# A change to a kernel

A Trainium2 kernel in raw Bass. Each change is traced through the code before it is run; then its result is given, and at the end why.

## The inputs

From the reference program:

~~~python
D_MODEL = 1024
BATCH = 1
SEQ = 256
DEPTH = 2
CHUNK = 64
Q_BLOCK = 128
N_BRANCHES = 3
BRANCH_WIDTH = 512
SB_HEADS = 8
SB_HEAD_DIM = BRANCH_WIDTH // SB_HEADS
CONV_CHANNELS = BRANCH_WIDTH
CONV_WIDTH = 31
GLA_HEADS = 4
GLA_KEY_DIM = BRANCH_WIDTH // 2
GLA_VALUE_DIM = BRANCH_WIDTH
GLA_HEAD_K = GLA_KEY_DIM // GLA_HEADS
GLA_HEAD_V = GLA_VALUE_DIM // GLA_HEADS
GLA_GATE_RANK = 16
GLA_GATE_TAU = 16.0
D_FF = 2816
NORM_EPS = 1e-6
IN_WIDTHS = (
    BRANCH_WIDTH, BRANCH_WIDTH, BRANCH_WIDTH,
    2 * CONV_CHANNELS,
    GLA_KEY_DIM, GLA_KEY_DIM, GLA_VALUE_DIM,
    GLA_VALUE_DIM,
    GLA_GATE_RANK,
    N_BRANCHES * D_MODEL,
)
IN_WIDTH = sum(IN_WIDTHS)
MEM_LEN = 256
HEAD_DIM = 64
LRU_WIDTH = 256
LRU_BLOCKS = 4
LRU_BLOCK = LRU_WIDTH // LRU_BLOCKS
CONV_WIDTH_2 = 4
LRU_C = 8.0
FOX_HEADS = 8
FOX_WIDTH = FOX_HEADS * HEAD_DIM
RET_HEADS = 4
RET_WIDTH = RET_HEADS * HEAD_DIM
MIX_WIDTH = LRU_WIDTH + FOX_WIDTH + RET_WIDTH
IN_WIDTH_2 = sum(SPLIT_SIZES)
def setup_inputs(seed=0):
    out = dict(first_inputs(seed))
    for name, value in second_inputs(seed + 1).items():
        if name != "x":
            out[name + "_2"] = value
    return out
def setup_inputs(seed=0):
    import zlib
    import numpy as np
    out = dict(_drawn_inputs(seed))
    spreads = {}
    factors = {'conv_ln_b': 2.773,
     'gla_b_alpha': 7.75,
     'post_mix_g_2': 4.241,
     'conv_b_2': 3.51,
     'b_rg_2': 8.0,
     'b_ig_2': 8.0,
     'pre_cross_g_2': 4.788,
     'post_cross_g_2': 4.456,
     'mem_norm_g_2': 2.884,
     'pre_ffn_g_2': 3.739,
     'post_ffn_g_2': 5.347}
    for name, (base, spread) in spreads.items():
        noise = np.random.default_rng([zlib.crc32(name.encode()), seed]).standard_normal(out[name].shape)
        drawn = base * np.exp(spread * noise) if base else spread * noise
        out[name] = __import__('jax').numpy.asarray(drawn.astype(out[name].dtype))
    for name, factor in factors.items():
        out[name] = (out[name] * factor).astype(out[name].dtype)
    return out
~~~

## The kernel

This version passes the check below. Parts that the changes do not touch are left out, as marked.

~~~python
from contextlib import ExitStack
import numpy as np
import concourse.bass as bass
from concourse import mybir
F32 = mybir.dt.float32
F32R = mybir.dt.float32r
I32 = mybir.dt.int32
ALU = mybir.AluOpType
ACT = mybir.ActivationFunctionType
AX = mybir.AxisListType
P = 128
DEPTH = 2
# ... lines 13 to 18 left out
NCHUNK = F // FC
RING = 3
AHEAD = 2
PAST = AHEAD + 1
# ... lines 23 to 33 left out
U_FFN = 3 * NCHUNK
U_MIX_A = 1 + 2 * 8 + 2 * 6 + 6 + 4
U_LAYER_A = 2 * U_FFN + U_MIX_A
U_MIX_B = 1 + 2 * 6 + 8 + 4 + 8
U_LAYER_B = U_MIX_B + U_FFN
assert U_MIX_A % RING == 0 and U_MIX_B % RING == 0 and U_FFN % RING == 0
UNITS = DEPTH * (U_LAYER_A + U_LAYER_B)
# ... lines 41 to 81 left out
PACK_B = {"conv_w": (0, 8), "conv_b": (8, 2), "b_r": (10, 2), "b_i": (12, 2), "lam": (14, 2), "fox_b": (16, 8),
# ... lines 83 to 106 left out
def _program(ctx, nc, d, out, counted):
    def sb(name, shape, dt=F32):
        return ctx.enter_context(nc.sbuf_tensor(name, shape, dt))
    def sem(name):
        return ctx.enter_context(nc.semaphore(name))
    S = Signals(sem, counted)
    done, after = S.done, S.after
    ps = ctx.enter_context(nc.psum_tensor("ps", [P, 8, 512], F32))
    x = sb("x", [P, TT, D])
    raw = sb("raw", [P, RING, 2048])
    w_hi = sb("w_hi", [P, RING, 2048], F32R)
    w_lo = sb("w_lo", [P, RING, 2048], F32R)
# ... lines 119 to 233 left out
    raw_landed = [sem(f"raw_landed{i}") for i in range(RING)]
    high_ready, low_ready, unit_done = sem("high_ready"), sem("low_ready"), sem("unit_done")
    pre_loaded, post_loaded, pack_loaded = sem("pre_gain_loaded"), sem("post_gain_loaded"), sem("pack_loaded")
    ident_loaded, x_loaded = sem("ident_loaded"), [sem(f"x_loaded{t}") for t in range(TT)]
# ... lines 238 to 246 left out
    CREDIT = RING
    class Layer:
        def __init__(self, block, l):
            self.l = l
            self.b = block == "B"
            self.unit0 = l * U_LAYER_B + DEPTH * U_LAYER_A if self.b else l * U_LAYER_A
            self.turn0 = l * (U_LAYER_B // RING) + DEPTH * U_LAYER_A // RING if self.b else l * (U_LAYER_A // RING)
            self.sub0 = l * 3 + 3 * DEPTH if self.b else l * 3
        def done_units(self, k):
            return self.unit0 + (k + 1 + CREDIT)
        def turn(self, k):
            return self.turn0 + (k // RING + 1)
        def ffn(self, n):
            return self.l + 2 * DEPTH if self.b else self.l * 2 + n
        def sub(self, j, per, n):
            return self.sub0 * per + (per * j + n)
    class Chunk(Layer):
        def __init__(self, L, c):
            self.l, self.b, self.sub0 = L.l, L.b, L.sub0
            self.unit0 = L.unit0 + (c - 2) * RING
            self.turn0 = L.turn0 + (c - 2)
    def cross_bank(g):
        return 2 * g if g < 2 else 2 + g
    block = ctx.enter_context(nc.Block())
    @block.sync
    def _(sp):
        def unit(L, k, halves):
            sp.wait_ge(low_ready, L.unit0 + (k + 1))
            sp.sem_inc(raw_free, 1)
            for dst, src in halves:
                sp.dma_start(dst, src).then_inc(raw_landed[k % RING], 16)
        def rows(w, l, k0, n, c0, width):
            return w[bass.ds(l, 1), k0:k0 + n * P, c0:c0 + width].rearrange("o (k p) n -> p (o k) n", p=P)
        def square(L, k, w, k0, c0):
            dst = raw[:, k % RING, :].rearrange("p (k n) -> p k n", k=4)
            unit(L, k, [(dst[:, 2 * i:2 * i + 2, :], rows(w, L.l, k0 + 2 * P * i, 2, c0, 512)) for i in range(2)])
        def narrow(L, k, w, c0, width):
            dst = raw[:, k % RING, 0:KD * width].rearrange("p (k n) -> p k n", k=KD)
            unit(L, k, [(dst[:, 4 * i:4 * i + 4, :], rows(w, L.l, 512 * i, 4, c0, width)) for i in range(2)])
        def gate_up(L, k, kh, wg, wu, c):
            dst = raw[:, k % RING, :].rearrange("p (k g n) -> p k g n", k=4, g=2)
# ... lines 288 to 292 left out
        def down(L, k, wd, c):
            dst = raw[:, k % RING, :].rearrange("p (k n) -> p k n", k=2)
            src = wd[bass.ds(L.l, 1), bass.ds(c * FC, FC), :].rearrange("o (k p) n -> p (o k) n", p=P)
            unit(L, k, [(dst[:, i:i + 1, :], src[:, i:i + 1, :]) for i in range(2)])
        def ffn(L, k0, wg, wu, wd):
            for kh in range(2):
                gate_up(L, k0 + kh, kh, wg, wu, 0)
# ... lines 300 to 303 left out
            chunk(1, k0 + 2)
            with sp.Fori(2, NCHUNK - 1) as c:
                chunk(c, k0 + 5, Chunk(L, c))
            chunk(NCHUNK - 1, k0 + U_FFN - 4)
            down(L, k0 + U_FFN - 1, wd, NCHUNK - 1)
        with sp.Fori(0, DEPTH) as l:
            L = Layer("A", l)
            ffn(L, 0, d["ffn1_w_gate"], d["ffn1_w_up"], d["ffn1_w_down"])
            k = U_FFN
# ... lines 313 to 331 left out
            assert k == U_FFN + U_MIX_A
            ffn(L, k, d["ffn2_w_gate"], d["ffn2_w_up"], d["ffn2_w_down"])
        with sp.Fori(0, DEPTH) as l:
            L = Layer("B", l)
# ... lines 336 to 349 left out
                for kh in range(2):
                    for half in range(2):
                        square(L, k, d[name], 512 * kh, 512 * half)
                        k += 1
            assert k == U_MIX_B
            ffn(L, k, d["w_gate_2"], d["w_up_2"], d["w_down_2"])
        last = Layer("B", DEPTH)
        for k in range(PAST):
            dst = raw[:, k, :].rearrange("p (k n) -> p k n", k=4)
            src = d["w_co_2"][DEPTH - 1, 0:512, 0:512].rearrange("(k p) n -> p k n", p=P)
            unit(last, k, [(dst[:, 2 * i:2 * i + 2, :], src[:, 2 * i:2 * i + 2, :]) for i in range(2)])
        for t in range(TT):
            sp.wait_ge(x_ready, 2 * 6 * DEPTH + t + 1)
            sp.dma_start(out[0, t * P:(t + 1) * P, :], x[:, t, :]).then_inc(stored, 16)
        sp.wait_ge(stored, 16 * TT)
    @block.gpsimd
    def _(pool):
# ... lines 367 to 382 stand in the diff
            hi, lo = left
            parts = [view(w[:, slot, :]) for w in (w_hi, w_lo)]
            passes = ((hi, 0), (hi, 1), (lo, 0))
            for t in range(TT):
                for half in range(halves):
                    for i, k in enumerate(tiles):
                        if before:
                            before(t, half * len(tiles) + i)
                        for n, (act, part) in enumerate(passes):
                            w = parts[part][:, i, :]
                            if halves > 1:
                                w = w[:, 512 * half:512 * half + 512]
# ... lines 395 to 400 left out
        def weights(L, k):
            pe.wait_ge(low_ready, L.done_units(k))
# ... lines 403 to 415 left out
        def square(L, k, left, first, bank, start, stop, before=None, mark=None):
            weights(L, k)
            products(left, range(first, first + 4), k % RING, by4, bank, start, stop, before, 1,
# ... lines 419 to 425 left out
        def rows_lead(L, j, before=lambda t, i: None):
# ... lines 427 to 441 left out
        def ffn(L, n, j, k0):
# ... lines 443 to 445 left out
            def gate_up(M, k):
                for kh in range(2):
                    square(M, k + kh, hT, 4 * kh, mid, kh == 0, kh == 1)
# ... lines 449 to 455 left out
            def down(M, k, c, start, before=None, left=bT, tiles=(KD, KD + 1), mark=None):
                weights(M, k)
                pe.wait_ge(gT_ready, f * NCHUNK + (c + 1))
                products(left, tiles, k % RING, by2, acc, start, mark is not None, before, 2, mark).then_inc(unit_done, 1)
            banks_free(L, j, 0)
            square(L, k0, hT, 0, early, True, False, rows_follow(L, j))
            square(L, k0 + 1, hT, 4, early, False, True, left_ready(L, j, 1))
            square(L, k0 + 2, hT, 0, mid, True, False)
# ... lines 464 to 467 left out
            square(L, k0 + 3, hT, 4, mid, False, True)
            if n:
                pe.wait_ge(*after("memory_low", "t1k1", L.l))
            down(L, k0 + 4, 0, True)
            with pe.Fori(2, NCHUNK - 1) as c:
                M = Chunk(L, c)
                hidden(c - 1)
                gate_up(M, k0 + 5)
                down(M, k0 + 7, c - 1, False)
            end, c = k0 + U_FFN - 1, NCHUNK - 1
            hidden(c - 1)
            gate_up(L, end - 3)
            down(L, end - 1, c - 1, False, first(lambda t: hidden(c) if t else None))
            down(L, end, c, False, rows_lead(L, j + 1), hT, (0, 1), lambda t: (ffn_out, 1))
# ... lines 482 to 484 left out
        def narrow(L, k, width, j):
            weights(L, k)
            pe.wait_ge(hT_ready, L.sub(j, 4, 4))
            view = lambda w: w[:, k % RING, 0:KD * width].rearrange("p (k n) -> p k n", k=KD)
            passes = ((hT_hi, view(w_hi)), (hT_hi, view(w_lo)), (hT_lo, view(w_hi)))
# ... lines 490 to 519 left out
        def gla_updates(l):
# ... lines 521 to 523 left out
            pe.sem_inc(pe_free, 1)
# ... lines 525 to 535 left out
        def gla_reads(l):
            pe.wait_ge(*after("gla_state", "last", l))
            pe.sem_inc(pe_free, 1)
# ... lines 539 to 614 left out
        def mixer_a(L):
            l, k = L.l, U_FFN
# ... lines 617 to 620 left out
            for n, name in enumerate(evicted):
                if n < 2:
                    banks_free(L, 1, n)
                else:
                    prev = evicted[n - 2]
                    pe.wait_ge(*after(f"{prev.split('_')[0]}_in", prev.split("_")[1], l))
# ... lines 627 to 635 left out
            for i, b in enumerate(A_SECTIONS):
                for half in range(2):
                    if i:
                        pe.wait_ge(*after("merge", f"branch{i - 1}_{half}", l))
# ... lines 640 to 654 left out
                for half in range(2):
                    pe.wait_ge(*after("gates", f"gate{i}_{half}", l))
# ... lines 657 to 673 left out
            for kh in range(2):
                for half in range(2):
                    square(L, k, hT, 4 * kh, lambda t, _, half=half: ps[:, 2 * t + half, :], kh == 0, kh == 1,
# ... lines 677 to 690 left out
        def fox_forget(l):
            pe.wait_ge(*after("fox_gate", "copied", l))
            pe.sem_inc(pe_free, 1)
# ... lines 694 to 802 left out
        def mixer_b(L):
# ... lines 804 to 806 left out
            read = [("fox_in", "q"), ("fox_in", "k"), ("lru_in", "xy"), ("fox_in", "v"), ("ret_in", "qk"),
                    ("ret_in", "g"), ("memory_in", "v0"), ("memory_in", "v1"), ("memory_in", "k0"), ("memory_in", "k1")]
# ... lines 809 to 835 left out
            acc = lambda half: (lambda t, _: ps[:, 2 * t + half, :])
# ... lines 837 to 852 left out
        def cross(L):
            l, k = L.l, 25
            acc = lambda half: (lambda t, _: ps[:, 2 * t + half, :])
# ... lines 856 to 918 left out
        nc.tensor.sem_inc(unit_done, CREDIT)
        pe.wait_ge(ident_loaded, 16)
        for kh in range(2):
            norm_turn(Layer("A", 0), 0, 0, kh)
        with pe.Fori(0, DEPTH) as l:
            L = Layer("A", l)
            ffn(L, 0, 0, 0)
            mixer_a(L)
            ffn(L, 1, 2, U_FFN + U_MIX_A)
        with pe.Fori(0, DEPTH) as l:
            L = Layer("B", l)
# ... lines 930 to 932 left out
        for kh in range(2):
            norm_turn(Layer("B", DEPTH), 0, 1, kh)
    @block.scalar
    def _(act):
        def high(L, k):
            slot = k % RING
            act.wait_ge(raw_landed[slot], L.turn(k) * 32)
            act.wait_ge(unit_done, L.unit0 + (k + 1))
            nc.scalar.activation(w_hi[:, slot, :], raw[:, slot, :], ACT.Copy).then_inc(high_ready, 1)
# ... lines 942 to 969 left out
        def norm_out(L, j, last, complete, half):
            m = 4.0 if half else 1.0
            def over(t):
                act.wait_ge(rstd_out_ready, L.sub(j, 2, t + 1))
                nc.scalar.activation(rows_of(L)[:, t, :].rearrange("p (h n) -> p h n", h=2), ps[:, 2 * t:2 * t + 2, :],
                                     ACT.Copy, scale=rstd_out[:, t:t + 1]).then_inc(out_copied, 1)
            def squares(t, h):
                act.wait_ge(*complete(t, h))
                if t:
                    act.wait_ge(sq_out, L.sub(j, 4, h + 1))
                nc.scalar.activation(pairbuf[:, 512 * h:512 * h + 512], ps[:, 2 * t + h, :], ACT.Square,
                                     accum_out=ss_out[:, 2 * t + h:2 * t + h + 1]).then_inc(sq_out, 1)
            def root_mean(t):
                act.wait_ge(sq_out, L.sub(j, 4, 2 * t + 2))
                act.wait_ge(sq_bias, L.sub(j, 2, t + 1))
                nc.scalar.activation(std_out[:, t:t + 1], ss_out[:, 2 * t + 1:2 * t + 2], ACT.Sqrt,
                                     bias=bias_out[:, t:t + 1], scale=m / D).then_inc(std_out_ready, 1)
            squares(0, 0)
            squares(0, 1)
            root_mean(0)
            squares(1, 0)
            over(0)
            turned(L, j + 1, 0, 0)
            squares(1, 1)
            root_mean(1)
            turned(L, j + 1, 0, 1)
            over(1)
            turned(L, j + 1, 1, 0)
            high(L, last + PAST)
            turned(L, j + 1, 1, 1)
        def ffn(L, n, j, k0):
            f = L.ffn(n)
            def silu(M, k, c, bank=6):
                multiplied(M, k)
# ... lines 1004 to 1010 left out
            def chunk(M, k, c):
                hidden(c - 1)
                high(M, k + AHEAD)
                high(M, k + 1 + AHEAD)
                silu(M, k + 1, c)
                high(M, k + 2 + AHEAD)
            if n:
                memory_std(L.l)
            high(L, k0 + 1 + AHEAD)
            norm_in(L, j)
            rms_ready(L, j)
            silu(L, k0 + 1, 0, 0)
            high(L, k0 + 2 + AHEAD)
# ... lines 1024 to 1026 left out
            high(L, k0 + 3 + AHEAD)
            silu(L, k0 + 3, 1)
            high(L, k0 + 4 + AHEAD)
            with act.Fori(2, NCHUNK - 1) as c:
                chunk(Chunk(L, c), k0 + 5, c)
            end, c = k0 + U_FFN - 1, NCHUNK - 1
            hidden(c - 1)
            high(L, end - 3 + AHEAD)
            high(L, end - 2 + AHEAD)
            silu(L, end - 2, c)
            high(L, end - 1 + AHEAD)
            hidden(c, hT_hi[:, 0:2, :])
            root(L, j)
            high(L, end + AHEAD)
            norm_out(L, j, end, lambda t, h: (unit_done, L.done_units(end)) if t and h else (ffn_out, f * 3 + (2 * t + h + 1)),
# ... lines 1042 to 1044 left out
        def rows(dst, src, stage, step, func=ACT.Copy):
            for t in range(TT):
                last = nc.scalar.activation(dst[:, t, :], src[:, t, :], func, scale=rstd_in[:, t:t + 1])
            last.then_inc(*done(stage, step))
# ... lines 1049 to 1102 left out
        def conv_out(l):
# ... lines 1104 to 1108 left out
            multiplied_gla = U_FFN + 17 + 5
            act.wait_ge(unit_done, Layer("A", l).done_units(multiplied_gla))
# ... lines 1111 to 1117 left out
        def mixer_a(L):
            l, k = L.l, U_FFN + 1
# ... lines 1120 to 1123 left out
            for n, name in enumerate(A_CHUNKS):
                high(L, k + AHEAD)
# ... lines 1126 to 1143 left out
                high(L, k + 1 + AHEAD)
# ... lines 1145 to 1152 left out
            for i, b in enumerate(A_SECTIONS):
                for half in range(2):
                    for kh in range(2):
                        high(L, k + AHEAD)
# ... lines 1157 to 1159 left out
                        if kh:
                            multiplied(L, k)
                            if i:
                                act.wait_ge(*after("merge", f"branch{i - 1}_{half}", l))
                            rows(sg[:, half, :, :], chunk_rows(half), "gates", f"gate{i}_{half}", ACT.Sigmoid)
# ... lines 1165 to 1169 left out
                for half in range(2):
                    high(L, k + AHEAD)
# ... lines 1172 to 1174 left out
            for n in range(4):
                high(L, k + AHEAD)
# ... lines 1177 to 1182 left out
            norm_out(L, 1, k - 1, mixed(L, k - 1, "mix_a_out"), False)
# ... lines 1184 to 1276 left out
        def mixer_b(L):
# ... lines 1278 to 1286 left out
            for n in range(6):
                if n != 1:
                    high(L, k + AHEAD)
# ... lines 1290 to 1296 left out
                high(L, k + 1 + AHEAD)
                if n == 0:
                    high(L, k + 2 + AHEAD)
# ... lines 1300 to 1314 left out
            for n in range(4):
                name = ("v0", "v1", "k0", "k1")[n]
                dst = (vm, km)[n // 2][:, :, (n % 2) * 512:(n % 2) * 512 + 512]
                for kh in range(2):
                    high(L, k + kh + AHEAD)
                    steps[2 * n + kh]()
                multiplied(L, k + 1)
                if name == "k0":
# ... lines 1323 to 1325 left out
            for n in range(4):
                high(L, k + AHEAD)
# ... lines 1328 to 1336 left out
            norm_out(L, 0, k - 1, mixed(L, k - 1, "mix_b_out"), False)
        def cross(L):
            l, k = L.l, 25
            for n in range(4):
# ... lines 1341 to 1343 left out
                if n:
                    high(L, k + AHEAD)
# ... lines 1346 to 1349 left out
            def q(t, first, last, step):
                cols = slice(512 * first, 512 * last)
                copy(cq[:, t, cols].rearrange("p (h n) -> p h n", n=512), ps[:, 2 * t + first:2 * t + last, :], "cross_in",
# ... lines 1353 to 1377 left out
            high(L, k + AHEAD)
# ... lines 1379 to 1383 left out
            for n in range(1, 4):
                high(L, k + AHEAD)
# ... lines 1386 to 1391 left out
            norm_out(L, 1, k - 1, mixed(L, k - 1, "cross_half"), False)
        act.dma_start(const[:, 0:P], d["const"][:, 0:P]).then_inc(ident_loaded, 16)
        for t in range(TT):
            act.dma_start(x[:, t, :], d["x"][0, t * P:(t + 1) * P, :]).then_inc(x_loaded[t], 16)
            if t == 0:
                gain(pre_g, 0, 0, pre_loaded)
        nc.scalar.sem_inc(out_copied, TT)
# ... lines 1399 to 1401 left out
        for t in range(TT):
            act.wait_ge(raw_landed[t], 32)
            nc.scalar.activation(w_hi[:, t, :], raw[:, t, :], ACT.Copy).then_inc(high_ready, 1)
            if t:
                rope()
            for kh in range(2):
                turned(Layer("A", 0), 0, t, kh)
        high(Layer("A", 0), AHEAD)
        for at, end in ((P, at), (at + width, CONST_ARRAY.shape[1])):
            act.dma_start(const[:, at:end], d["const"][:, at:end]).then_inc(const_loaded, 16)
        with act.Fori(0, DEPTH) as l:
            L = Layer("A", l)
            ffn(L, 0, 0, 0)
            mixer_a(L)
            ffn(L, 1, 2, U_FFN + U_MIX_A)
        with act.Fori(0, DEPTH) as l:
            L = Layer("B", l)
            mixer_b(L)
            cross(L)
            ffn(L, 0, 2, U_MIX_B)
        act.wait_ge(pre_loaded, 16 * (6 * DEPTH + 1))
    @block.vector
    def _(dve):
        V = nc.vector
        def flat(w):
# ... lines 1427 to 1432 stand in the diff
                V.reciprocal(rstd_in[:, t:t + 1], std_in[:, t:t + 1]).then_inc(rstd_ready, 1)
            dve.wait_ge(rstd_ready, L.sub(j, 2, TT))
        def prepare(L, j):
            dve.wait_ge(post_loaded, L.sub(j, 16, 16))
            dve.wait_ge(pre_loaded, L.sub(j, 16, 32))
            V.tensor_tensor(both_b if L.b else both_a, post_g[:, :], pre_g[:, :], ALU.mult).then_inc(prepared, 1)
            for t in range(TT):
                dve.wait_ge(x_ready, L.sub(j, 2, t + 1))
                V.tensor_tensor(x_pre[:, t, :], x[:, t, :], pre_g[:, :], ALU.mult).then_inc(prepared, 1)
        def low(L, j, t, kh):
            dve.wait_ge(hT_hi_ready, L.sub(j, 4, 2 * t + kh + 1))
# ... lines 1444 to 1450 stand in the diff
            for t in range(TT):
                for h in range(2):
                    dve.wait_ge(sq_out, L.sub(j, 4, 2 * t + h + 1))
                    if h == 0:
                        V.tensor_scalar(bias_out[:, t:t + 1], ss_out[:, 2 * t:2 * t + 1], m / D, m * EPS, ALU.mult,
                                        ALU.add).then_inc(sq_bias, 1)
                    cols = slice(512 * h, 512 * h + 512)
                    V.tensor_tensor(xn[:, t, cols], ps[:, 2 * t + h, :], both_g[:, cols], ALU.mult).then_inc(weighted, 1)
                    if (t, h) == (1, 0):
                        low(L, j + 1, 0, 0)
                dve.wait_ge(std_out_ready, L.sub(j, 2, t + 1))
                V.reciprocal(rstd_out[:, t:t + 1], std_out[:, t:t + 1]).then_inc(rstd_out_ready, 1)
                dve.wait_ge(rstd_out_ready, L.sub(j, 2, t + 1))
                for kh in range(2):
                    cols = slice(512 * kh, 512 * kh + 512)
                    dve.wait_ge(weighted, L.sub(j, 4, 2 * t + kh + 1))
                    V.scalar_tensor_tensor(xn[:, t, cols], xn[:, t, cols], rstd_out[:, t:t + 1], x_pre[:, t, cols], ALU.mult,
                                           ALU.add).then_inc(h_ready, 1)
            for t, kh in ((0, 1), (1, 0), (1, 1)):
                low(L, j + 1, t, kh)
            for t in range(TT):
                dve.wait_ge(out_copied, L.sub(j, 2, 2 + t + 1))
# ... lines 1473 to 1478 stand in the diff
                dve.wait_ge(silu_ready, f * NCHUNK + (c + 1))
                for t in range(TT):
                    up = V.scalar_tensor_tensor(hid[:, t, :], ps[:, bank + t, FC:2 * FC], rstd_in[:, t:t + 1], sil[:, t, :],
                                                ALU.mult, ALU.mult)
                up.then_inc(hid_ready, 1)
            def hidden_low(c, hi=bT_hi[:, KD:KD + 2, :], lo=bT_lo[:, KD:KD + 2, :]):
# ... lines 1485 to 1506 stand in the diff
            l = L.l
            multiplied(L, k)
            V.tensor_copy(lrT[0:RANK, :], ps[0:RANK, 6, 0:T]).then_inc(*done("gla_rank", "turned"))
        def gla_logits(l):
            dve.wait_ge(*after("gla_alpha", "logits", l))
            for t in range(TT):
                s = slice(t * T, (t + 1) * T)
                V.scalar_tensor_tensor(nla[:, s], ps[:, 7, s], rstd_in[:, t:t + 1], packed(PACK_A, "b_alpha"), ALU.mult,
                                       ALU.add).then_inc(*done("gla_keep", "logits" if t else "logits0"))
        def gla_keep(l):
            dve.wait_ge(*after("gla_soft", "abs", l))
            V.tensor_scalar(nla, nla, -1.0, 0.0, ALU.mult, ALU.max).then_inc(*done("gla_keep", "max"))
# ... lines 1519 to 1528 left out
        def gla_states(l):
            dve.wait_ge(*after("gla_updates", "updates", l))
            dve.wait_ge(*after("gla_exp", "chunk", l))
            for n in range(4):
                for c in range(2):
                    t, half = n // 2, n % 2
                    update = ps[:, 6 + half, (2 * c + t) * P:(2 * c + t + 1) * P]
                    step = "last" if (n, c) == (3, 1) else f"n{n}c{c}"
# ... lines 1537 to 1560 left out
        def gla_low(l):
            for c in range(4):
                dve.wait_ge(*after("gla_out_high", f"out{c | 1}", l))
                V.scalar_tensor_tensor(bT_lo[:, c, :], two(6)[:, c, :], packed(PACK_A, "gla_g")[:, c:c + 1],
                                       flat(bT_hi[:, c, :]), ALU.mult, ALU.subtract).then_inc(
                    *done("gla_out_low", "out" if c == 3 else f"out{c}"))
# ... lines 1567 to 1573 left out
        def conv_taps(l, first, last):
            w = packed(PACK_A, "conv_w").rearrange("p (c w) -> p c w", c=4)
            for i in range(first, min(last, CW - 1) + 1):
                for c in range(4):
# ... lines 1578 to 1581 left out
                    else:
                        dve.wait_ge(*after("conv_taps", f"tap{i - 1}_{c}", l))
                        V.scalar_tensor_tensor(conv_y[:, c, :], src, w[:, c, i:i + 1], conv_y[:, c, :], ALU.mult,
                                               ALU.add).then_inc(*done("conv_taps", f"tap{i}_{c}"))
        def conv_centre(l):
# ... lines 1587 to 1591 left out
            for t in range(TT):
                V.tensor_scalar(conv_n[:, t, :], ps[:, 6 + t, :], cmu[:, t:t + 1], None,
                                ALU.subtract).then_inc(*done("conv_norm", f"centred{t}"))
# ... lines 1595 to 1601 left out
        def conv_low(l):
            dve.wait_ge(*after("conv_out", "high", l))
            V.tensor_tensor(bT_lo[:, 0:4, :], conv_y, flat(bT_hi[:, 0:4, :]), ALU.subtract).then_inc(*done("conv_out_low", "out"))
# ... lines 1605 to 1618 left out
        def sb_exponent(l, c):
# ... lines 1620 to 1622 left out
            V.tensor_tensor(z, z, ps[:, 6:8, 0:384], ALU.subtract).then_inc(*done("sb_keep", f"exponent{c}"))
        def sb_low(l, c):
            dve.wait_ge(*after("sb_out_high", f"out{c}", l))
            tiles = lambda w: w[:, 4 + c, :].rearrange("p (t n) -> p t n", t=TT)
            V.tensor_tensor(tiles(bT_lo), ps[:, 6:8, 384:512], flat(tiles(bT_hi)),
                            ALU.subtract).then_inc(*done("sb_out_low", f"out{c}"))
        def merge(L, k, i, half):
            l = L.l
            multiplied(L, k)
            dve.wait_ge(*after("gates", f"gate{i}_{half}", l))
            out_, rows = merged[:, :, half * 512:half * 512 + 512], sg[:, half, :, :]
            if i == 0:
                V.tensor_tensor(out_, rows, ps[:, 2 * half:2 * half + 2, :], ALU.mult).then_inc(*done("merge", f"branch{i}_{half}"))
                return
            V.tensor_tensor(rows, rows, ps[:, 2 * half:2 * half + 2, :], ALU.mult).then_inc(*done("merge", f"gated{i}_{half}"))
            dve.wait_ge(*after("merge", f"gated{i}_{half}", l))
            V.tensor_tensor(out_, out_, rows, ALU.add).then_inc(*done("merge", f"branch{i}_{half}"))
        def merged_low(l, kh):
            for t in range(TT):
                dve.wait_ge(*after("merged_high", f"k{kh}t{t}", l))
                tiles = (slice(None), slice(4 * kh, 4 * kh + 4), slice(t * P, (t + 1) * P))
                V.tensor_tensor(hT_lo[tiles], ps[:, 4 + 2 * kh + t, :].rearrange("p (c n) -> p c n", c=4),
# ... lines 1645 to 1672 stand in the diff
                    merged_low(l, 0)
                if m >= 4:
                    merge(L, k + n, i, m - 4)
                if n % 2 == 0 and 2 <= n <= 8:
                    sb_low(l, n // 2 - 1)
                if n % 2 == 0 and n < 8:
                    sb_keep(l, n // 2)
                if n % 2 == 1 and n < 8:
                    sb_exponent(l, n // 2)
                if n < 11:
                    some_taps()
                if n == 12:
                    conv_centre(l)
                    conv_normed(l)
# ... lines 1687 to 1694 stand in the diff
                V.reciprocal(rstd_mem[:, t:t + 1], std_mem[:, t:t + 1]).then_inc(*done("memory_rows", f"rstd{t}"))
                dve.wait_ge(*after("memory_rows", f"rstd{t}", l))
                V.scalar_tensor_tensor(mem_rows[:, t, :], mem_rows[:, t, :], rstd_mem[:, t:t + 1], mem_g, ALU.mult,
                                       ALU.mult).then_inc(*done("memory_rows", f"normed{t}"))
        def memory_low(l):
            for t in range(TT):
                for kh in range(2):
                    dve.wait_ge(*after("memory_high", f"t{t}k{kh}", l))
                    tiles = (slice(None), slice(4 * kh, 4 * kh + 4), slice(t * P, (t + 1) * P))
                    V.tensor_tensor(bT_lo[tiles], ps[:, 2 * t + kh, :].rearrange("p (c n) -> p c n", c=4),
                                    flat(bT_hi[tiles]), ALU.subtract).then_inc(*done("memory_low", f"t{t}k{kh}"))
        def rope_angles():
# ... lines 1707 to 1714 left out
            for name, table, quarter in (("sin", sin, 0.0), ("cos", cos, 0.25)):
                ROUND = 1.5 * 2 ** 23
                steps = [
                    lambda: V.tensor_scalar(WHOLE, ANGLE, 1.0 / (2 * np.pi), quarter, ALU.mult, ALU.add),
                    lambda: V.tensor_scalar(WHOLE, WHOLE, ROUND, None, ALU.add),
                    lambda: V.tensor_scalar(WHOLE, WHOLE, ROUND, None, ALU.subtract),
                    lambda: V.scalar_tensor_tensor(table, WHOLE, -TURN[0], ANGLE, ALU.mult, ALU.add),
                    lambda: V.scalar_tensor_tensor(table, WHOLE, -TURN[1], table, ALU.mult, ALU.add),
                    lambda: V.scalar_tensor_tensor(table, WHOLE, -TURN[2], table, ALU.mult, ALU.add),
                    lambda: V.tensor_scalar(table, table, quarter * 2 * np.pi, PI_BELOW, ALU.add, ALU.min),
                    lambda: V.tensor_scalar(table, table, -PI_BELOW, None, ALU.max)]
                for n, step in enumerate(steps):
                    label = name if n == len(steps) - 1 else f"{name}{n}"
                    step().then_inc(*done("rope_angles", label))
                    dve.wait_ge(*after("rope_angles", label, 0))
        def fox_gate(L):
# ... lines 1731 to 1741 stand in the diff
        def fox_sums(l):
            dve.wait_ge(*after("fox_decay", "sums", l))
            V.tensor_copy(fcum.rearrange("p t h -> p (t h)"), ps[:, 7, 0:16]).then_inc(*done("fox_gate", "sums"))
            V.tensor_copy(fcT[0:8, :], ps[0:8, 7, 128:384]).then_inc(*done("fox_gate", "rows0"))
            V.tensor_copy(fcT[64:72, :], ps[64:72, 7, 128:384]).then_inc(*done("fox_gate", "rows"))
        def lru_lambda(l):
            e, s, s2, acc = lru_t, lru_c, stat[:, 100:102], stat[:, 102:104]
            def then(ins, step):
                ins.then_inc(*done("lru_lambda", step))
                dve.wait_ge(*after("lru_lambda", step, l))
            then(V.tensor_scalar(lsp, packed(PACK_B, "lam"), -1.0, 0.0, ALU.mult, ALU.max), "max")
            dve.wait_ge(*after("lru_act", "lambda", l))
# ... lines 1754 to 1761 left out
            then(V.tensor_tensor(acc, acc, s, ALU.mult), "half")
            then(V.scalar_tensor_tensor(lsp, acc, 2.0, lsp, ALU.mult, ALU.add), "softplus")
            then(V.tensor_scalar(lsp, lsp, -LRU_C, None, ALU.mult), "scaled")
        def lru_conv(l):
# ... lines 1766 to 1770 left out
            for i in range(CW2):
                for c in range(2):
# ... lines 1773 to 1776 left out
                    else:
                        dve.wait_ge(*after("lru_conv", f"tap{i - 1}_{c}", l))
                        V.scalar_tensor_tensor(dst, src, w[:, c, i:i + 1], dst, ALU.mult,
                                               ALU.add).then_inc(*done("lru_conv", f"tap{i}_{c}"))
# ... lines 1781 to 1805 left out
        def lru_low(l):
            dve.wait_ge(*after("lru_act", "high", l))
            V.tensor_tensor(hT_lo[:, 0:2, :], lru[0].rearrange("p (c t) -> p c t", c=2), flat(hT_hi[:, 0:2, :]),
                            ALU.subtract).then_inc(*done("lru_low", "out"))
        def fox_rows(l, g):
# ... lines 1811 to 1814 left out
            for i in range(2):
                for e in range(2):
                    b, h = 2 * i + e, 2 * (2 * (g % 2) + i) + e
                    src, decay = ps[:, 6 + e, i * T:i * T + n], fcum[:, t, h:h + 1]
                    label = f"rows{g}" if b == 3 else f"rows{g}_{b}"
                    if t:
                        V.tensor_scalar(fl[:, b, 0:P], src[:, 0:P], decay, None, ALU.add).then_inc(
                            *done("fox_rows", f"early{g}_{b}"))
# ... lines 1823 to 1828 left out
        def fox_weights(l, g):
# ... lines 1830 to 1833 left out
            for b in range(4):
                V.tensor_scalar(fl[:, b, 0:n], fl[:, b, 0:n], frd[:, b:b + 1], None, ALU.mult).then_inc(
                    *done("fox_rows", f"weights{g}" if b == 3 else f"weights{g}_{b}"))
        def fox_low(l, g):
# ... lines 1838 to 1840 left out
            V.tensor_tensor(hT_lo[tiles], ps[:, 4, 0:256].rearrange("p (c t) -> p c t", c=2), flat(hT_hi[tiles]),
                            ALU.subtract).then_inc(*done("fox_out_low", f"out{g}"))
        def ret_rope(l):
# ... lines 1844 to 1847 left out
            for t in range(TT):
                wave = {"c": cos[:, 32 * t:32 * t + 32].unsqueeze(1).broadcast_to([P, 8, 32]),
                        "s": sin[:, 32 * t:32 * t + 32].unsqueeze(1).broadcast_to([P, 8, 32])}
                for u, (same, other, op) in enumerate((("c", "s", ALU.subtract), ("c", "s", ALU.add))):
# ... lines 1852 to 1870 left out
        def ret_norm(l):
# ... lines 1872 to 1878 left out
            V.tensor_tensor(y, ps[:, 6, :].rearrange("p (h v) -> p h v", h=8),
                            rstat3.unsqueeze(2).broadcast_to([P, 8, 64]), ALU.subtract).then_inc(*done("ret_norm", "centred"))
# ... lines 1881 to 1884 left out
        def ret_gated(l):
            dve.wait_ge(*after("ret_std", "std", l))
            V.reciprocal(rstat3, rstat2).then_inc(*done("ret_norm", "over"))
            dve.wait_ge(*after("ret_in", "g", l))
            V.tensor_tensor(ry_f, ry_f, rg_f, ALU.mult).then_inc(*done("ret_norm", "with_g"))
            dve.wait_ge(*after("ret_norm", "with_g", l))
            y = ry_f.rearrange("p (h v) -> p h v", h=8)
            V.tensor_tensor(y, y, rstat3.unsqueeze(2).broadcast_to([P, 8, 64]), ALU.mult).then_inc(*done("ret_norm", "gated"))
        def ret_low(l):
            dve.wait_ge(*after("ret_out_high", "out", l))
            V.tensor_tensor(hT_lo[:, 6:8, :], ps[:, 6, :].rearrange("p (c t) -> p c t", c=2), flat(hT_hi[:, 6:8, :]),
                            ALU.subtract).then_inc(*done("ret_out_low", "out"))
# ... lines 1897 to 1936 stand in the diff
                V.tensor_reduce(m, ps[:, 2 * (g % 2) + g // 2, :].rearrange("p (h n) -> p h n", h=2), AX.X,
                                ALU.max).then_inc(*done("cross_max", f"top{g}"))
                dve.wait_ge(*after("cross_max", f"top{g}", l))
                V.tensor_scalar(m, m, -1.0, None, ALU.mult).then_inc(*done("cross_max", f"max{g}"))
            def weights(g):
                dve.wait_ge(*after("cross_exp", f"g{g}h1", l))
                V.reciprocal(crd[:, 2 * g:2 * g + 2], cden[:, 2 * g:2 * g + 2]).then_inc(*done("cross_rows", f"over{g}"))
                dve.wait_ge(*after("cross_rows", f"over{g}", l))
                for i in range(2):
                    w = cp[g % 2][:, 2 * (g // 2) + i, :]
                    V.tensor_scalar(w, w, crd[:, 2 * g + i:2 * g + i + 1], None,
                                    ALU.mult).then_inc(*done("cross_rows", f"weights{g}" if i else f"weights{g}_0"))
            def out_low(g):
                t, half = g % 2, g // 2
                dve.wait_ge(*after("cross_out_high", f"out{g}", l))
                tiles = (slice(None), slice(4 * half, 4 * half + 4), slice(t * P, (t + 1) * P))
                V.tensor_tensor(hT_lo[tiles], ps[:, cross_bank(g), :].rearrange("p (c n) -> p c n", c=4),
                                flat(hT_hi[tiles]), ALU.subtract).then_inc(*done("cross_out_low", f"out{g}"))
            top(0)
            top(1)
            weights(0)
            top(2)
            weights(1)
# ... lines 1960 to 1969 stand in the diff
        for t in range(TT):
            dve.wait_ge(x_loaded[t], 16)
            for kh in range(2):
                cols = slice(512 * kh, 512 * kh + 512)
                V.tensor_tensor(xn[:, t, cols], x[:, t, cols], pre_g[:, cols], ALU.mult).then_inc(h_ready, 1)
            if t:
# ... lines 1976 to 1981 stand in the diff
            L = Layer("A", l)
            ffn(L, 0, 0, 0)
            mixer_a(L)
            ffn(L, 1, 2, U_FFN + U_MIX_A)
        with dve.Fori(0, DEPTH) as l:
            L = Layer("B", l)
            mixer_b(L)
            cross(L)
            ffn(L, 0, 2, U_MIX_B)
        dve.wait_ge(hT_ready, 4 * (6 * DEPTH + 1))
    return S.seen
TURN = (6.28125, 0.0019350051879882812, 2 * np.pi - 6.28125 - 0.0019350051879882812)
# ... lines 1994 to 1996 left out
def _layout(inputs):
# ... lines 1998 to 2019 left out
    for l in range(DEPTH):
# ... lines 2021 to 2029 left out
        for name, source in (("w_r", "w_rg_2"), ("w_i", "w_ig_2")):
            at, _ = PACK_B[name]
# ... lines 2032 to 2036 left out
def kernel(**inputs):
# ... lines 2038 to 2041 left out
    for _ in range(2):
# ... lines 2043 to 2049 left out
~~~

## The check

Each version is built for the chip and then run in the instruction-level simulator with its race detector on. The run must end, and the outputs must be finite and agree with the reference within bounds. A version can fail by a data race, a semaphore race, a deadlock, NaN or inf, wrong values, a read of memory that it has not written, or a refusal by the build. The simulator fills memory that was never written with NaN and refuses most reads of bytes that still belong to an earlier tile.

## Change 1, to the kernel above

~~~diff
--- before.py
+++ after.py
@@ -367,16 +367,6 @@
         nc.gpsimd.sem_inc(low_ready, 1)
         pool.wait_ge(x_loaded[0], 16)
         nc.gpsimd.sem_inc(low_ready, CREDIT - 1)
-        total = UNITS + PAST
-        def low(slot, u):
-            pool.wait_ge(high_ready, u + 1)
-            nc.gpsimd.tensor_tensor(w_lo[:, slot, :], raw[:, slot, :], w_hi[:, slot, :].bitcast(F32),
-                                    ALU.subtract).then_inc(low_ready, 1)
-        with pool.Fori(0, total // RING) as r:
-            for slot in range(RING):
-                low(slot, r * RING + slot)
-        for slot in range(total % RING):
-            low(slot, total - total % RING + slot)
     @block.tensor
     def _(pe):
         def products(left, tiles, slot, view, bank, start, stop, before=None, halves=1, mark=None):
@@ -1427,6 +1417,10 @@
             return w.bitcast(F32)
         def multiplied(L, k):
             dve.wait_ge(unit_done, L.done_units(k))
+        def weight_low(L, k):
+            slot = k % RING
+            dve.wait_ge(high_ready, L.unit0 + (k + 1))
+            V.tensor_tensor(w_lo[:, slot, :], raw[:, slot, :], flat(w_hi[:, slot, :]), ALU.subtract).then_inc(low_ready, 1)
         def norm_in(L, j):
             for t in range(TT):
                 dve.wait_ge(std_ready, L.sub(j, 2, t + 1))
@@ -1444,7 +1438,7 @@
             tiles = (slice(None), slice(4 * kh, 4 * kh + 4), slice(t * P, (t + 1) * P))
             V.tensor_tensor(hT_lo[tiles], ps[:, 6 - 2 * t + kh, :].rearrange("p (c n) -> p c n", c=4),
                             flat(hT_hi[tiles]), ALU.subtract).then_inc(hT_ready, 1)
-        def norm_out(L, j, half):
+        def norm_out(L, j, last, half):
             m = 4.0 if half else 1.0
             rows, both_g = (out_b, both_b) if L.b else (out_a, both_a)
             dve.wait_ge(prepared, L.sub(j, 3, 3))
@@ -1473,6 +1467,7 @@
                 V.tensor_tensor(rows[:, t, :], rows[:, t, :], post_g[:, :], ALU.mult).then_inc(scaled, 1)
                 dve.wait_ge(scaled, L.sub(j, 2, t + 1))
                 V.tensor_tensor(x[:, t, :], x[:, t, :], rows[:, t, :], ALU.add).then_inc(x_ready, 1)
+            weight_low(L, last + PAST)
         def ffn(L, n, j, k0):
             f = L.ffn(n)
             def hidden(c, bank=6):
@@ -1485,22 +1480,35 @@
                 dve.wait_ge(gT_hi_ready, f * NCHUNK + (c + 1))
                 V.tensor_tensor(lo, ps[:, 4, :].rearrange("p (i t) -> p i t", i=2), flat(hi),
                                 ALU.subtract).then_inc(gT_ready, 1)
+            weight_low(L, k0 + 1 + AHEAD)
             norm_in(L, j)
             if n:
                 memory_rows(L.l)
             hidden(0, 0)
+            weight_low(L, k0 + 2 + AHEAD)
             hidden_low(0)
             if n:
                 memory_low(L.l)
+            weight_low(L, k0 + 3 + AHEAD)
             hidden(1)
+            weight_low(L, k0 + 4 + AHEAD)
             prepare(L, j)
             with dve.Fori(2, NCHUNK - 1) as c:
+                M, k = Chunk(L, c), k0 + 5
                 hidden_low(c - 1)
+                weight_low(M, k + AHEAD)
+                weight_low(M, k + 1 + AHEAD)
                 hidden(c)
+                weight_low(M, k + 2 + AHEAD)
+            end = k0 + U_FFN - 1
             hidden_low(NCHUNK - 2)
+            weight_low(L, end - 3 + AHEAD)
+            weight_low(L, end - 2 + AHEAD)
             hidden(NCHUNK - 1)
+            weight_low(L, end - 1 + AHEAD)
             hidden_low(NCHUNK - 1, hT_hi[:, 0:2, :], hT_lo[:, 0:2, :])
-            norm_out(L, j, not L.b)
+            weight_low(L, end + AHEAD)
+            norm_out(L, j, end, not L.b)
         def two(bank):
             return ps[:, bank:bank + 2, :].rearrange("p b (c t) -> p (b c) t", c=2)
         def gla_rank_rows(L, k):
@@ -1645,28 +1653,45 @@
                                 flat(hT_hi[tiles]), ALU.subtract).then_inc(*done("merged_low", f"k{kh}t{t}"))
         def mixer_a(L):
             l, k = L.l, U_FFN
+            weight_low(L, k + 3)
             norm_in(L, 1)
             gla_rank_rows(L, k + 1)
+            weight_low(L, k + 4)
+            weight_low(L, k + 5)
             gla_logits(l)
+            weight_low(L, k + 6)
+            weight_low(L, k + 7)
             gla_keep(l)
+            weight_low(L, k + 8)
+            weight_low(L, k + 9)
             gla_keys(l)
+            weight_low(L, k + 10)
             gla_states(l)
+            weight_low(L, k + 11)
+            weight_low(L, k + 12)
             conv_glu(l)
             gla_rows(l)
+            weight_low(L, k + 13)
             gla_gated(l)
+            weight_low(L, k + 14)
             conv_in(l)
             taps = [0]
             def some_taps():
                 conv_taps(l, taps[0], taps[0] + 1)
                 taps[0] += 2
+            for n in range(2):
+                weight_low(L, k + 15 + n)
+                some_taps()
+            weight_low(L, k + 17)
+            gla_low(l)
+            some_taps()
+            weight_low(L, k + 18)
             for _ in range(2):
-                some_taps()
-            gla_low(l)
-            for _ in range(3):
                 some_taps()
             k += 17
             for n in range(18):
                 i, m = n // 6, n % 6
+                weight_low(L, k + n + AHEAD)
                 if n == 15:
                     conv_low(l)
                 if n == 17:
@@ -1687,8 +1712,12 @@
                 if n == 13:
                     prepare(L, 1)
             assert taps[0] >= CW
+            k += 18
+            weight_low(L, k + AHEAD)
             merged_low(l, 1)
-            norm_out(L, 1, False)
+            for n in range(1, 4):
+                weight_low(L, k + n + AHEAD)
+            norm_out(L, 1, k + 3, False)
         def memory_rows(l):
             for t in range(TT):
                 dve.wait_ge(*after("memory_std", f"std{t}", l))
@@ -1731,11 +1760,13 @@
             l = L.l
             multiplied(L, 1)
             V.tensor_copy(fcT[0:8, :], ps[0:8, 6, 0:T]).then_inc(*done("fox_gate", "copied"))
+            weight_low(L, 4)
             dve.wait_ge(*after("fox_forget", "turned", l))
             dve.wait_ge(pack_loaded, l * 16 + (16 * DEPTH + 16))
             for t in range(TT):
                 V.scalar_tensor_tensor(flog[:, t, :], ps[:, 6, T + t * 8:T + t * 8 + 8], rstd_in[:, t:t + 1], packed(PACK_B, "fox_b"),
                                        ALU.mult, ALU.add).then_inc(*done("fox_gate", "logits" if t else "logits0"))
+            weight_low(L, 5)
             dve.wait_ge(*after("fox_soft", "ln", l))
             z = flog.rearrange("p t h -> p (t h)")
             V.scalar_tensor_tensor(z, z, 0.0, ftmp, ALU.min, ALU.subtract).then_inc(*done("fox_gate", "log"))
@@ -1897,40 +1928,63 @@
         def mixer_b(L):
             l = L.l
             V.memset(lxT[:, :, 0:PAD2], 0.0).then_inc(*done("lru_turn", "pad"))
+            weight_low(L, 3)
             norm_in(L, 0)
             fox_gate(L)
+            weight_low(L, 6)
             fox_sums(l)
+            weight_low(L, 7)
             lru_lambda(l)
+            for k in (8, 9, 10, 11):
+                weight_low(L, k)
             lru_conv(l)
             fox_rows(l, 0)
+            weight_low(L, 12)
             fox_weights(l, 0)
+            weight_low(L, 13)
             ret_rope(l)
             fox_rows(l, 1)
+            weight_low(L, 14)
             lru_log(l)
+            weight_low(L, 15)
             ret_turned(l)
             fox_weights(l, 1)
+            weight_low(L, 16)
             lru_square(l)
             fox_low(l, 0)
             ret_scores(l, 0)
+            weight_low(L, 17)
             ret_scores(l, 1)
             lru_scan(l)
+            weight_low(L, 18)
             fox_low(l, 1)
             fox_rows(l, 2)
             fox_weights(l, 2)
+            weight_low(L, 19)
             lru_low(l)
+            weight_low(L, 20)
             fox_rows(l, 3)
             fox_weights(l, 3)
+            weight_low(L, 21)
             fox_low(l, 2)
             ret_norm(l)
+            weight_low(L, 22)
             ret_gated(l)
+            weight_low(L, 23)
             ret_low(l)
             fox_low(l, 3)
+            weight_low(L, 24)
             prepare(L, 0)
+            weight_low(L, 25)
+            weight_low(L, 26)
             dve.wait_ge(*after("memory_keys", "k1", l))
-            norm_out(L, 0, False)
+            norm_out(L, 0, 24, False)
         def cross(L):
             l = L.l
+            weight_low(L, 28)
             norm_in(L, 1)
+            weight_low(L, 29)
+            weight_low(L, 30)
             def top(g):
                 dve.wait_ge(*after("cross_logits", f"logits{g}", l))
                 m = cmax[:, 2 * g:2 * g + 2]
@@ -1960,10 +2014,14 @@
             top(3)
             weights(2)
             weights(3)
+            weight_low(L, 31)
             for g in range(4):
                 out_low(g)
+            for k in (32, 33):
+                weight_low(L, k)
             prepare(L, 1)
-            norm_out(L, 1, False)
+            weight_low(L, 34)
+            norm_out(L, 1, 32, False)
         V.memset(uT[:, :, 0:CPAD], 0.0).then_inc(*done("start", "pad"))
         dve.wait_ge(*after("start", "pad", 0))
         dve.wait_ge(pre_loaded, 16)
@@ -1976,6 +2034,8 @@
                 rope_angles()
             for kh in range(2):
                 low(Layer("A", 0), 0, t, kh)
+            weight_low(Layer("A", 0), t)
+        weight_low(Layer("A", 0), AHEAD)
         V.sem_inc(x_ready, TT)
         dve.wait_ge(const_loaded, 16 * 4)
         with dve.Fori(0, DEPTH) as l:
~~~

### Trace

**Step 1. Hunks in order.**
- gpsimd block: removes the `low` loop (wait `high_ready` u+1, write `w_lo`, increment `low_ready`). Two credits stay, `sem_inc(low_ready, 1)` and `sem_inc(low_ready, CREDIT - 1)`.
- vector: adds `weight_low` (reads `raw`, `w_hi`; writes `w_lo`; waits `high_ready`; increments `low_ready`).
- `norm_out`: new parameter `last`, and `weight_low(L, last + PAST)` at its end.
- `ffn`: lows of k0+3 to end+2, and the new argument.
- `mixer_a`: lows of k+3 to k+40; taps regrouped.
- `fox_gate`: lows 4 and 5.
- `mixer_b`: lows 3 and 6 to 26. `cross`: lows 28 to 34.
- prologue: lows 0, 1, 2.

**Step 2. Is every unit lowered once, in order?** Prologue: 0, 1, 2. `ffn`: k0+3, +4, +5, +6. The loop has `k = k0 + 5` and three units per trip: c=2 gives k0+7, 8, 9, c=3 gives k0+10, 11, 12, and c=NCHUNK-2 ends at k0+3·NCHUNK-3 = end-2. Then come end-1, end, end+1, end+2, and end+3 from `norm_out`, so k0+3 to k0+U_FFN+2.
`mixer_a`, relative to U_FFN: 3; 4, 5; 6, 7; 8, 9; 10; 11, 12; 13; 14; 15, 16; 17; 18; the n loop with k=17 gives 19 to 36; k=35 gives 37, then 38, 39, 40; `norm_out(L, 1, k + 3)` gives 38+3 = 41. U_MIX_A = 1+16+12+6+4 = 39, so the next ffn starts at 39+3 = 42. Contiguous.
`mixer_b`: 3; 4, 5; 6; 7; 8 to 11; 12 to 26; 24+3 = 27. `cross`: 28; 29, 30; 31; 32, 33; 34; 32+3 = 35. U_MIX_B = 1+12+8+4+8 = 33, and ffn starts at 36. The last layer runs 3 past, which matches `PAST` and the three extra loads of the sync block. The sum is UNITS+3, equal to the removed `total`. Slots agree since every base is a multiple of RING.

**Step 3. Operands and buffer hazards.** The input `raw` is F32 and `flat(w_hi)` is bitcast F32. The output `w_lo` is F32R, as the pool instruction had it. All lie in SBUF from partition 0, so the two-input quadrant condition of the Trainium skill's VectorE page is not met. Overwriting `w_lo[slot]` for unit k needs the tensor engine past unit k-3: `high` waits `unit_done` at `L.unit0 + (k + 1)`, which with three credits means k-2 units done, that is units 0 to k-3, and `high_ready` passes that on. Reloading `raw` waits `low_ready`. The removed block's waits (`high_ready`, u+1) reappear in `weight_low` with the same number.

**Step 4. Can VectorE block itself in `ffn`?** The new danger is a low placed before work that its high depends on. Low k0+3: scalar issues `high(L, k0 + 1 + AHEAD)` before its `norm_in`, and it needs unit k0. k0+4 follows `hidden(0, 0)`; scalar's high follows `silu(L, k0 + 1, 0, 0)`. k0+5 needs unit k0+2; k0+6 needs k0+3, whose low is already issued.
Loop, c=2: `hidden_low(1)`, then low k0+7 needs unit k0+4, whose `gT_ready` 1 came from `hidden_low(0)`; low k0+8 needs unit k0+5; `hidden(2)`; low k0+9 needs unit k0+6. Scalar's `chunk` has the same order. A middle trip shifts all by three.
Tail: end+1 needs unit end-2. end+2 needs end-1, which waits only on earlier gT. end+3 needs unit `end`; scalar issues it before `turned(L, j + 1, 1, 1)` and VectorE waits for it after every low of rows. No cycle.

**Step 5. Mixers.** In `mixer_a` the first low stands before `norm_in`. Whether scalar waits for `rstd_ready` before its high of U_FFN+3 lies in lines 1120 to 1123, left out. The scalar part of `mixer_b` before its first high, and the start of `cross`, are also left out. The printed scalar lines put highs at the head of each trip, and no cycle can be shown from them. In `merge` at n, `weight_low(L, k + n + AHEAD)` needs unit k+n-1, whose gates precede it. `for kh...: high(L, k + AHEAD)` matches it one for one.

**Step 6. Taps.** Before: 2, `gla_low`, 3. After: 2, `gla_low`, 1, 2. Both make five calls ahead of the loop, and `taps[0]` is 10 in both.

**Step 7. Who increments `low_ready` now?** Before, credits and lows were all on gpsimd, so each value had one meaning. Now gpsimd adds 1, waits `x_loaded[0]` 16, and adds 2, while VectorE adds 1 per unit. Is gpsimd's second increment ordered before VectorE's first?
VectorE's first low needs `high_ready` 1. Scalar produces that after `raw_landed[0]` 32, and unit 0's load waits only `low_ready` ≥ 1, which the first credit gives. VectorE also waits `x_loaded[0]`, but that is a DMA semaphore both engines wait on, not one gpsimd raises after its second credit. `pre_loaded` comes from a DMA too. No printed wait joins the two.

**Step 8. Which wait can either meet?** Sync's unit 1 waits `low_ready` ≥ 2. The value is 1 after the first credit. It reaches 2 by VectorE's low of unit 0 (1+1), or 3 by gpsimd's credit (1+2). Unit 2 waits ≥ 3: 1+2, or 1+1+1. Unit 3 waits ≥ 4: three credits plus one low, or one credit plus three lows. In each case the data stays safe, because low 0 must have run. But different unordered increments can satisfy the same wait, and the count no longer names one event. The tensor engine's first wait is 4, with the same ambiguity.
The other credits, such as `nc.tensor.sem_inc(unit_done, CREDIT)` and `V.sem_inc(x_ready, TT)`, sit on the engine that produces the semaphore. This one no longer does.

**Step 9. Weighing.** Coverage of units, buffer ordering and the printed interleavings hold. The foremost fault is the split producer of `low_ready`: sync's wait for 2 can be met by gpsimd's credit or by VectorE's first low, with nothing between them. It occurs at start-up, ahead of any hang in the unprinted mixer lines. Values would stay right, so the check would pass only if its detector tolerates this. The forecast is a semaphore race.

Verdict before the run: it fails with a semaphore race (chance of passing: 40 in 100).

### Result

The version failed with a semaphore race.

~~~text
SemaphoreRace: DVE (I-7345) increments semaphore 104:low_ready from 3 to 4 and is not ordered after SP (I-72)'s wait for it >= 2, which can be met by Pool (I-1388) (incremented it to 3) and also by this update: on hardware the wait may pass after either.
~~~

## Trying a fix

Step 7 found this fault. Pool's second credit (I-1388, 1 to 3) can satisfy SP I-72's wait for `low_ready` >= 2. DVE I-7345, counted from 3 to 4, follows neither that wait nor that credit. The first `weight_low` must follow both credits.

~~~diff
--- before.py
+++ after.py
@@ -2024,4 +2024,5 @@
             norm_out(L, 1, 32, False)
         V.memset(uT[:, :, 0:CPAD], 0.0).then_inc(*done("start", "pad"))
+        dve.wait_ge(low_ready, CREDIT)
         dve.wait_ge(*after("start", "pad", 0))
         dve.wait_ge(pre_loaded, 16)
~~~

Before any low, only Pool raises `low_ready`, by 1 and then 2, so VectorE's wait for 3 counts exactly both credits and orders every later increment after them. Pool needs only `x_loaded[0]`, which no low feeds, so the new wait cannot close a cycle, and no count changes. The remaining risk is a hang in the mixers, whose first scalar lines are left out; it weighs less than the closed race. Chance of passing: 77 in 100.

The patched version passed the check.

The run confirms that one wait closes the race and that no second fault shows in the simulator; the patched version was not run on a chip. It cures the fault: `dve.wait_ge(low_ready, CREDIT)` adds a real order. It holds VectorE only for Pool's `x_loaded[0]`, which the prologue awaits anyway, and keeps every line of the change. The wait could also stand just ahead of the prologue loop's first `weight_low`.

## Why change 1 failed

The deciding rule, which the message's last clause reflects: an increment that a wait did not count, and that could also meet it, must be ordered after that wait, or after the increments it counted. In the kernel before the change both credits and the lows stood in program order on Pool.

By the code's arithmetic only the checker objects (not run on a chip). Units 1 and 2 load into `raw` slots that no earlier unit uses. At most three credits exist, so a value of k+4 always implies k+1 lows.

The trace in hindsight. The forecast was right. Steps 7 and 8 decided it.

Step 8, "because low 0 must have run", is false for unit 1 or 2 admitted by credits 1+2 = 3 with no low; the unused slots protect them. Step 4, "waits only on earlier gT", is false: that `down` also waits for `low_ready` in `weights`, and it passes `first(lambda t: hidden(c) if t else None)`. The body of the tensor engine's `hidden` is left out; VectorE's `hidden(NCHUNK - 1)`, which it presumably needs, comes before the low of end+2. Step 5, "highs at the head of each trip", is false: `if n != 1` in `mixer_b` and `if n:` in `cross` skip one. Its "matches it one for one" is false too: the `for kh` loop makes 12 of the 18 highs, and the second `for half` loop of each section makes the other six; the `weight_low` it names stands in the loop of `mixer_a`, not in `merge`.

Step 5's doubt about a hang rested on left-out lines. The patched version keeps those lows where the change put them and passed, so in the simulator it is settled; on a chip, not run.

To carry over. When the counting work of a semaphore moves to another engine, check that its initial credits move too, or that the new producer's increments are ordered after those credits or after the waits that the credits can meet.
